# A change to a kernel

A Trainium2 kernel in raw Bass. Each change is traced through the code before it is run; then its result is given, and at the end why.

## The inputs

From the reference program:

~~~python
D_MODEL = 1024
BATCH = 1
SEQ = 256
DEPTH = 2
HEAD_DIM = 64
MLA_HEADS = 8
MLA_Q_RANK = 192
MLA_KV_RANK = 128
MLA_NOPE = 64
MLA_ROPE = 32
MLA_V = 64
ROPE_THETA = 10000.0
FOX_HEADS = 8
DSA_HEADS = 8
IDX_HEADS = 8
IDX_DIM = 32
DSA_MAX_TOPK = 256
N_BRANCH = 3
BRANCH_WIDTH = MLA_HEADS * MLA_V
D_FF = 2816
CONV_WIDTH = 3
Q_BLOCK = 128
LN_EPS = 1e-5
RMS_EPS = 1e-6
DEEPNORM_ALPHA = (2 * DEPTH) ** 0.25
DEEPNORM_BETA = (8 * DEPTH) ** -0.25
SPLIT_SIZES = (
    MLA_Q_RANK, MLA_KV_RANK, MLA_ROPE,
    FOX_HEADS * HEAD_DIM, FOX_HEADS * HEAD_DIM, FOX_HEADS * HEAD_DIM, FOX_HEADS,
    DSA_HEADS * HEAD_DIM, HEAD_DIM, HEAD_DIM,
    IDX_HEADS * IDX_DIM, IDX_DIM, IDX_HEADS,
    N_BRANCH * D_MODEL,
)
D_IN = sum(SPLIT_SIZES)
kernel_name = 'hybrid_mla_fox_dsa_deepnorm'
_drawn_inputs = setup_inputs
def setup_inputs(seed: int = 0) -> dict:
    key = jax.random.key(seed)
    ks = jax.random.split(key, 20)
    f32 = jnp.float32
    nrm = lambda k, shape, scale: jax.random.normal(k, shape, f32) * scale
    x = nrm(ks[0], (BATCH, SEQ, D_MODEL), 1.0)
    start = jax.random.randint(ks[1], (BATCH, 1), 0, 1024, dtype=jnp.int32)
    positions = start + jnp.arange(SEQ, dtype=jnp.int32)[None, :]
    w_in = nrm(ks[2], (DEPTH, D_MODEL, D_IN), D_MODEL ** -0.5)
    b_gate = nrm(ks[3], (DEPTH, N_BRANCH, D_MODEL), 0.02)
    b_forget = 1.0 + 3.0 * jax.random.uniform(ks[4], (DEPTH, FOX_HEADS), f32)
    mla_q_norm = 1.0 + nrm(ks[5], (DEPTH, MLA_Q_RANK), 0.02)
    mla_kv_norm = 1.0 + nrm(ks[6], (DEPTH, MLA_KV_RANK), 0.02)
    mla_w_uq = nrm(ks[7], (DEPTH, MLA_Q_RANK, MLA_HEADS * (MLA_NOPE + MLA_ROPE)), MLA_Q_RANK ** -0.5)
    mla_w_ukv = nrm(ks[8], (DEPTH, MLA_KV_RANK, MLA_HEADS * (MLA_NOPE + MLA_V)), MLA_KV_RANK ** -0.5)
    w_branch = nrm(ks[9], (DEPTH, N_BRANCH, BRANCH_WIDTH, D_MODEL), DEEPNORM_BETA * BRANCH_WIDTH ** -0.5)
    w_out = nrm(ks[10], (DEPTH, D_MODEL, D_MODEL), DEEPNORM_BETA * D_MODEL ** -0.5)
    ln1_g = 1.0 + nrm(ks[11], (DEPTH, D_MODEL), 0.02)
    ln1_b = nrm(ks[12], (DEPTH, D_MODEL), 0.02)
    ffn_w_up = nrm(ks[13], (DEPTH, D_MODEL, 2 * D_FF), D_MODEL ** -0.5)
    ffn_conv_w = nrm(ks[14], (DEPTH, CONV_WIDTH, D_FF), CONV_WIDTH ** -0.5)
    ffn_conv_b = nrm(ks[15], (DEPTH, D_FF), 0.02)
    ffn_w_down = nrm(ks[16], (DEPTH, D_FF, D_MODEL), DEEPNORM_BETA * D_FF ** -0.5)
    ln2_g = 1.0 + nrm(ks[17], (DEPTH, D_MODEL), 0.02)
    ln2_b = nrm(ks[18], (DEPTH, D_MODEL), 0.02)
    return {'x': x, 'positions': positions, 'w_in': w_in, 'b_gate': b_gate, 'b_forget': b_forget,
            'mla_q_norm': mla_q_norm, 'mla_kv_norm': mla_kv_norm, 'mla_w_uq': mla_w_uq, 'mla_w_ukv': mla_w_ukv,
            'w_branch': w_branch, 'w_out': w_out, 'ln1_g': ln1_g, 'ln1_b': ln1_b,
            'ffn_w_up': ffn_w_up, 'ffn_conv_w': ffn_conv_w, 'ffn_conv_b': ffn_conv_b, 'ffn_w_down': ffn_w_down,
            'ln2_g': ln2_g, 'ln2_b': ln2_b}
def setup_inputs(seed=0):
    import zlib
    import numpy as np
    out = dict(_drawn_inputs(seed))
    spreads = {}
    factors = {'b_gate': 8.0, 'mla_q_norm': 8.0, 'mla_kv_norm': 8.0, 'ffn_conv_b': 8.0}
    for name, (base, spread) in spreads.items():
        noise = np.random.default_rng([zlib.crc32(name.encode()), seed]).standard_normal(out[name].shape)
        drawn = base * np.exp(spread * noise) if base else spread * noise
        out[name] = __import__('jax').numpy.asarray(drawn.astype(out[name].dtype))
    for name, factor in factors.items():
        out[name] = (out[name] * factor).astype(out[name].dtype)
    return out
~~~

## The kernel

This version passes the check below. Parts that the changes do not touch are left out, as marked.

~~~python
from contextlib import ExitStack
import numpy as np
import concourse.bass as bass
from concourse import mybir
F32 = mybir.dt.float32
F32R = mybir.dt.float32r
BF16 = mybir.dt.bfloat16
I32 = mybir.dt.int32
ACT = mybir.ActivationFunctionType
ALU = mybir.AluOpType
AX = mybir.AxisListType
P = 128
T = 256
NT = T // P
DM = 1024
KD = DM // P
H = 8
NB = 3
HD = 64
ROPE = 32
HALF = ROPE // 2
QK = HD + ROPE
QR = 192
KVR = 128
IH, IDIM = 8, 32
DFF = 2816
FT = DFF // P
# ... lines 28 to 33 left out
OFFS = [sum(WIDTHS[:i]) for i in range(len(WIDTHS) + 1)]
(C_CQ, C_CKV, C_KR, C_FQ, C_FK, C_FV, C_FL, C_SQ, C_SK, C_SV, C_IQ, C_IK, C_IW, C_GATE, DIN) = OFFS
ZW = C_GATE
# ... lines 37 to 51 stand in the diff
assert NP % 2 == 0 and NP % RAW == 0
MASKED = -1e30
LOWEST = -3.0e38
TAKEN = -3.3e38
SLOTS = NB * H
# ... lines 57 to 59 left out
ODD.update({H * (b + 1) + LAG_V + (b < NB - 1) + t: ("turn", NT * b + t) for b in range(NB) for t in range(NT)})
ODD_ORDER = sorted(ODD)
ODD_NO = {s: i for i, s in enumerate(ODD_ORDER)}
# ... lines 63 to 69 stand in the diff
B_Z = ((0, 1), (2, 3), (0, 1), (2, 3), (0, 1), (6, 7))
B_KV = ((2, 3), (4, 5))
PER = dict(
    weights_hi=NP, weights_lo=NP, panel_used=NP,
    x_ready=4 * NT, x_turned=4 * NT, x_hi_ready=4 * NT, x_lo_ready=4 * NT,
# ... lines 75 to 81 stand in the diff
    odd_product=N_ODD, odd_job_read=N_ODD, outputs_lo_ready=NB * NT, index_head_added=6, index_masked=NT, selection_ready=1,
    proj_product=NB * KD * 3 // 4, proj_gated=NB * KD, merged_added=(NB - 1) * KD, merged_hi_ready=KD, merged_lo_ready=KD,
    residual_product=4, variances_ready=2 * NT, deviations_ready=2 * NT,
    conv_first_tap=FT, conv_ready=FT, gelu_ready=FT, hidden_ready=FT, hidden_hi_ready=FT, hidden_lo_ready=FT,
)
def build_program(nc, x, positions, w_in, b_gate, b_forget, q_norm, kv_norm, w_uq, w_ukv, w_branch, w_out,
                  ln1_g, ln1_b, w_up, conv_w, conv_b, w_down, ln2_g, ln2_b, out):
    ctx = ExitStack()
    with ctx:
        def sb(name, shape, dt=F32):
            return ctx.enter_context(nc.sbuf_tensor(name, shape, dt))
        def sem(name):
            return ctx.enter_context(nc.semaphore(name))
        s_weights_hi = sem("weights_hi")
        s_weights_lo = sem("weights_lo")
        s_panel_used = sem("panel_used")
        s_x_ready = sem("x_ready")
# ... lines 99 to 105 left out
        s_z_even_ready = sem("z_even_ready")
        s_z_odd_ready = sem("z_odd_ready")
# ... lines 108 to 114 left out
        s_mla_q_product = sem("mla_q_product")
        s_mla_q_ready = sem("mla_q_ready")
        s_rotated = sem("rotated")
        s_mla_kv_product = sem("mla_kv_product")
        s_mla_kv_even_ready = sem("mla_kv_even_ready")
        s_mla_kv_odd_ready = sem("mla_kv_odd_ready")
# ... lines 121 to 131 left out
        s_probs_ready = sem("probs_ready")
        s_probs_turned = sem("probs_turned")
        s_turned_probs_ready = sem("turned_probs_ready")
# ... lines 135 to 143 left out
        s_proj_gated = sem("proj_gated")
# ... lines 145 to 147 left out
        s_residual_product = sem("residual_product")
        s_variances_ready = sem("variances_ready")
        s_deviations_ready = sem("deviations_ready")
# ... lines 151 to 153 left out
        s_hidden_ready = sem("hidden_ready")
        s_hidden_hi_ready = sem("hidden_hi_ready")
# ... lines 156 to 162 stand in the diff
        s_setup = ctx.enter_context(nc.semaphore("setup_steps"))
        s_out = ctx.enter_context(nc.semaphore("outputs_stored"))
        BEFORE = dict(weights_lo=RAW)
        def at(name, l, count):
            return l * PER[name] + count + BEFORE.get(name, 0)
        ps = ctx.enter_context(nc.psum_tensor("ps", [P, 8, 512], F32))
        raw = sb("raw", [P, RAW, PANEL])
        w_hi = sb("w_hi", [P, 2, PANEL], F32R)
        w_lo = sb("w_lo", [P, 2, PANEL], F32R)
        x_tok = sb("x_tok", [P, NT, DM])
# ... lines 173 to 181 left out
        vecs = sb("vecs", [P, P])
# ... lines 183 to 185 left out
        eps = sb("eps", [P, 2])
        ot_hi = sb("ot_hi", [P, NB * 4, T], F32R)
        ot_lo = sb("ot_lo", [P, NB * 4, T], F32R)
        group = sb("group", [P, 4])
# ... lines 190 to 194 left out
        def sized(stack):
            return lambda name, shape, dt=F32: stack.enter_context(nc.sbuf_tensor(name, shape, dt))
        with ExitStack() as over:
            so = sized(over)
            mg_hi = so("mg_hi", [P, KD, T], F32R)
            mg_lo = so("mg_lo", [P, KD, T], F32R)
# ... lines 201 to 248 left out
        with ExitStack() as ffn:
# ... lines 250 to 255 left out
            res = sf("res", [P, NT, DM])
            ln_g = sf("ln_g", [P, DM])
            ln_b = sf("ln_b", [P, DM])
            stats = sf("stats", [P, NT, 2, 6])
            mv = sf("mv", [P, NT, 2])
            lnv = sf("lnv", [P, NT, 4])
        with ExitStack() as start:
            ss_ = sized(start)
            pos_row = ss_("pos_row", [P, T], I32)
            pos_col = ss_("pos_col", [P, NT], I32)
            pos_f = ss_("pos_f", [P, T])
            pos_c = ss_("pos_c", [P, NT])
            freq = ss_("freq", [P, HALF])
# ... lines 269 to 271 left out
        SPAN = (slice(0, P), slice(P, 3 * P))
# ... lines 273 to 288 left out
        def keys_values(c, t):
            src = ps[:, B_KV[c][t], :].rearrange("p (h n) -> p h n", n=2 * HD)
            k = k_tok[:, t, 4 * QK * c:4 * QK * (c + 1)].rearrange("p (h n) -> p h n", n=QK)
# ... lines 292 to 298 stand in the diff
        def weight_rows(w, l, r0, nr, c0, ncol):
            return w[bass.ds(l, 1), r0:r0 + nr, c0:c0 + ncol].rearrange("a (k p) n -> p (a k) n", p=P)
        def view(buf, slot, k, ncol, k0=0, nk=None):
            nk = k - k0 if nk is None else nk
            return buf[:, slot, 0:k * ncol].rearrange("p (k n) -> p k n", k=k)[:, k0:k0 + nk, :]
        def halves(l, p):
            s = p % RAW
            def cut(w, r0, k, c0, ncol):
                a = k // 2
                return [(view(raw, s, k, ncol, 0, a), weight_rows(w, l, r0, a * P, c0, ncol)),
                        (view(raw, s, k, ncol, a), weight_rows(w, l, r0 + a * P, (k - a) * P, c0, ncol))]
# ... lines 310 to 324 stand in the diff
                n, c = divmod(p - BR_AT, 2)
                wb = w_branch[bass.ds(l, 1), n].rearrange("a k n -> a k n")
                return [(view(raw, s, 4, 512, 2 * i, 2),
# ... lines 328 to 334 stand in the diff
            c, g = divmod(p - DOWN_AT, len(DOWN_K))
            return cut(w_down, P * sum(DOWN_K[:g]), DOWN_K[g], 512 * c, 512)
        def up_halves(l, s, f):
# ... lines 338 to 360 stand in the diff
                    for dst, src in halves(l, p):
                        sp.dma_start(dst, src).then_inc(loaded[p % RAW], 16)
            for t in range(NT):
                sp.wait_ge(s_x_ready, DEPTH * PER["x_ready"] + 2 * t + 2)
                sp.dma_start(out[0, P * t:P * t + P, :], x_tok[:, t, :]).then_inc(s_out, 16)
            sp.wait_ge(s_out, 16 * NT)
        @block.tensor
        def _(pe):
            def product(dst, a_hi, a_lo, b_hi, b_lo, first, last):
                pe.matmul(dst, a_hi, b_hi, start=first, stop=False)
                pe.matmul(dst, a_hi, b_lo, start=False, stop=False)
                return pe.matmul(dst, a_lo, b_hi, start=False, stop=last)
            def panel(l, p, k, ncol):
                pe.wait_ge(s_weights_lo, at("weights_lo", l, p + 1))
                return view(w_hi, p % 2, k, ncol), view(w_lo, p % 2, k, ncol)
            def by_token(l, p, k_of, nk, ncol, lhs, banks, first, last):
                whi, wlo = panel(l, p, nk, ncol)
                for t in range(NT):
                    tok = slice(P * t, P * t + P)
                    for k in range(nk):
                        kk = k_of + k
# ... lines 382 to 387 stand in the diff
                        pe.wait_ge(s_x_ready, at("x_ready", l, 4 * j + 2 * t + half + 1))
                        for k in range(KD // 2):
                            kk = KD // 2 * half + k
# ... lines 391 to 393 left out
            def z_panel(l, i, half):
                if half == 0 and 2 <= i <= 4:
                    pe.wait_ge(s_z_even_ready, at("z_even_ready", l, i - 1))
                    pe.wait_ge(s_z_odd_ready, at("z_odd_ready", l, i - 1))
                if half == 0 and i == 5:
                    pe.wait_ge(s_mla_q_ready, at("mla_q_ready", l, NT))
# ... lines 400 to 403 left out
                ins.then_inc(s_panel_used, 1)
            def latents(l):
                pe.wait_ge(s_latents_normed, at("latents_normed", l, 1))
                for t in range(NT):
                    pe.transpose(ps[:, B_LAT[0], P * t:P * t + P], cn[:, t, 0:P], ident[:])
# ... lines 409 to 442 stand in the diff
                if s % 2 == 0:
                    pe.wait_ge(s_weights_lo, at("weights_lo", l, p + 1))
                if s == 0:
                    pe.wait_ge(s_z_even_ready, at("z_even_ready", l, 5))
                    pe.wait_ge(s_z_odd_ready, at("z_odd_ready", l, 5))
                if s >= 2:
                    pe.wait_ge(s_gate_ready, at("gate_ready", l, s - 1))
                whi, wlo = view(w_hi, p % 2, KD, T), view(w_lo, p % 2, KD, T)
                cols = slice(P * (s % 2), P * (s % 2) + P)
# ... lines 452 to 548 left out
            def values(l, hh):
# ... lines 550 to 559 left out
                cols, buf = slice(HD * h, HD * h + HD), hh % 2
                pe.matmul(ps[:, B_O[0], cols], pts[:, buf, 0:P], v[0], start=True, stop=True)
                pe.matmul(ps[:, B_O[1], cols], pts[:, buf, P:T], v[0], start=True, stop=False)
                pe.matmul(ps[:, B_O[1], cols], pts[:, buf, T:3 * P], v[1], start=False, stop=True).then_inc(s_head_output, 1)
            def branch_panel(l, q):
                n, c = divmod(q, 2)
                whi, wlo = panel(l, BR_AT + q, 4, 512)
                if c == 0:
                    pe.wait_ge(s_outputs_lo_ready, at("outputs_lo_ready", l, NT * (n + 1)))
                for jj in range(4):
                    u = 8 * n + 4 * c + jj
                    if u == 0:
# ... lines 572 to 579 stand in the diff
                        ins = product(dst, whi[:, k, cols], wlo[:, k, cols], ot_hi[:, 4 * n + k, :],
                                      ot_lo[:, 4 * n + k, :], k == 0, k == 3)
                    if jj < 3:
                        ins.then_inc(s_proj_product, 1)
                ins.then_inc(s_panel_used, 1)
            def ffn_up(l, f, slot, first):
                pe.wait_ge(s_weights_lo, at("weights_lo", l, UP_AT + f + 1))
                if not first:
                    pe.wait_ge(s_hidden_ready, at("hidden_ready", l, f - 1))
                whi, wlo = view(w_hi, slot, KD, 2 * P), view(w_lo, slot, KD, 2 * P)
                for i in range(2):
                    for k in range(KD):
                        cols = slice(P * i, P * i + P)
# ... lines 593 to 596 left out
            with pe.Fori(0, DEPTH) as l:
                turn_x(l, 0)
                pe.wait_ge(s_vecs, 16 * N_VECS * (l + 1))
                pe.transpose(ps[:, 2, 0:P], vecs[:], ident[:]).then_inc(s_vectors_turned, 1)
# ... lines 601 to 606 left out
                latents(l)
# ... lines 608 to 620 stand in the diff
                    if s < SLOTS:
# ... lines 622 to 635 left out
                    if 0 <= s - SLOTS < 4:
# ... lines 637 to 670 stand in the diff
                        act.wait_ge(s_x_turned, at("x_turned", l, 4 * j + 2 * t + half + 1))
                        dst, src = x_half(t, half)
                        act.activation(xt_hi[dst], src, ACT.Copy).then_inc(s_x_hi_ready, 1)
            def z_out(l, i):
                act.wait_ge(s_z_product, at("z_product", l, i + 1))
                act.activation(z1[:, 0, ZC * i:ZC * i + ZC], ps[:, B_Z[i][0], 0:ZC], ACT.Copy).then_inc(s_z_even_ready, 1)
            def gate(l, s):
                if s % 2 == 1:
                    act.wait_ge(s_panel_used, at("panel_used", l, GATE_AT + s // 2 + 1))
# ... lines 680 to 718 left out
            def softmax_exp(l, hh):
# ... lines 720 to 723 left out
                for t in range(NT):
                    cols = SPAN[t]
# ... lines 726 to 761 left out
            def load_norm(l, g, b):
# ... lines 763 to 775 stand in the diff
                for p in range(GATE_AT):
# ... lines 777 to 779 left out
                    if p == 2:
                        act.wait_ge(s_latent_squares, at("latent_squares", l, 1))
                        act.activation(small[:, 4:6], small[:, 0:2], ACT.Sqrt, scale=1.0 / QR, bias=eps[:, 1:2])
                        act.activation(small[:, 6:8], small[:, 2:4], ACT.Sqrt, scale=1.0 / KVR,
                                           bias=eps[:, 1:2]).then_inc(s_latent_rms, 1)
                    if p == 4:
# ... lines 786 to 805 stand in the diff
                        act.drain()
# ... lines 807 to 850 left out
        @block.vector
# ... lines 852 to 860 stand in the diff
                        dve.wait_ge(s_x_hi_ready, at("x_hi_ready", l, 4 * j + 2 * t + half + 1))
                        dst, src = x_half(t, half)
                        dve.tensor_tensor(xt_lo[dst], src, xt_hi[dst].bitcast(F32), ALU.subtract)\
                           .then_inc(s_x_lo_ready, 1)
            def z_out(l, i):
                dve.wait_ge(s_panel_used, at("panel_used", l, Z_LAST[i] + 1))
                dve.tensor_copy(z1[:, 1, ZC * i:ZC * i + ZC], ps[:, B_Z[i][1], 0:ZC]).then_inc(s_z_odd_ready, 1)
            def rms_sums(l):
                dve.drain()
# ... lines 870 to 1011 left out
            def merged_lo(l, j):
                dve.wait_ge(s_merged_hi_ready, at("merged_hi_ready", l, j + 1))
                dve.scalar_tensor_tensor(mg_lo[:, j, :], merged[:, j, :], 0.5, mg_hi[:, j, :].bitcast(F32),
                                             ALU.mult, ALU.subtract).then_inc(s_merged_lo_ready, 1)
            def residual(l, j, c, t):
                cols = slice(512 * c, 512 * c + 512)
                dve.drain()
# ... lines 1019 to 1025 stand in the diff
                dve.drain()
                dve.bn_stats(stats[:, t, c, :], res[:, t, cols])
            def norm(l, j):
                for t in range(NT):
                    residual(l, j, 1, t)
                    dve.drain()
# ... lines 1032 to 1044 stand in the diff
                dve.wait_ge(s_conv_first_tap, at("conv_first_tap", l, f + 1))
                dve.scalar_tensor_tensor(cv[:, buf, 1:T], ps[:, buf, 0:T - 1], column(vec_t, V_CW + FT, f),
                                         cv[:, buf, 1:T], ALU.mult, ALU.add)
                dve.drain()
                dve.scalar_tensor_tensor(cv[:, buf, 2:T], ps[:, buf, 0:T - 2], column(vec_t, V_CW, f),
                                             cv[:, buf, 2:T], ALU.mult, ALU.add).then_inc(s_conv_ready, 1)
            def hidden(l, f, buf, first):
# ... lines 1052 to 1054 left out
                dve.tensor_tensor(hf[:, buf, :], ge[:, buf, :], ps[:, buf, T:2 * T], ALU.mult).then_inc(s_hidden_ready, 1)
            def hidden_lo(l, f, buf):
# ... lines 1057 to 1072 stand in the diff
            dve.tensor_copy(pos_c[:], pos_col[:])
            dve.drain()
# ... lines 1075 to 1077 left out
            dve.drain()
            dve.scalar_tensor_tensor(dist[:], dist[:], -1.0, dist[:], ALU.mult, ALU.max)
            dve.tensor_scalar(turns[:], ang[:], 1.0 / (2 * np.pi), ROUND, ALU.mult, ALU.add)
            dve.drain()
            dve.tensor_scalar(turns[:], turns[:], -ROUND, None, ALU.add)
            dve.drain()
            for part in TWO_PI:
                dve.scalar_tensor_tensor(ang[:], turns[:], -part, ang[:], ALU.mult, ALU.add)
                dve.drain()
            dve.tensor_scalar(angc[:], ang[:], np.pi / 2, None, ALU.add)
            dve.drain()
            dve.tensor_scalar(turns[:], angc[:], np.pi, -2 * np.pi, ALU.is_gt, ALU.mult)
            dve.drain()
            dve.tensor_tensor(angc[:], angc[:], turns[:], ALU.add)
# ... lines 1092 to 1107 stand in the diff
                        z_out(l, Z_LAST.index(p))
                    if p == 1:
                        rms_sums(l)
                    if p == 2:
                        rms_scale(l)
# ... lines 1113 to 1125 stand in the diff
                    if p == Z_AT[4][1] + 1:
                        log_forget(l)
                index_keys(l)
                for s in range(LAST_SLOT + 1):
# ... lines 1130 to 1150 left out
                    if 0 <= s - SLOTS < 4:
                        split_lo(l, BR_AT + s - SLOTS + 1)
                        merge(l, s - SLOTS)
                for q in (4, 5):
# ... lines 1155 to 1161 stand in the diff
                    if q == 2:
                        residual(l, 0, 0, 0)
# ... lines 1164 to 1169 stand in the diff
                        hidden(l, f - 1, (f - 1) % 2, f < 3)
                    if f >= 2:
# ... lines 1172 to 1185 left out
        def _(pool):
# ... lines 1187 to 1195 left out
                               pattern=[[1, P]], channel_multiplier=-1).then_inc(s_const, 1)
            pool.wait_ge(s_pool, 2)
# ... lines 1198 to 1205 stand in the diff
                for t in range(NT):
                    for dst, c, scale in ((fq_aug, C_FQ, HD ** -0.5), (fk_aug, C_FK, 1.0)):
# ... lines 1208 to 1219 left out
                for u in range(KD, NB * KD):
                    pool.wait_ge(s_proj_gated, at("proj_gated", l, u + 1))
                    if u >= 2 * KD:
# ... lines 1223 to 1228 stand in the diff
def kernel(**inputs):
    import concourse.bacc as bacc
# ... lines 1231 to 1237 left out
~~~

## The check

Each version is built for the chip and then run in the instruction-level simulator with its race detector on. The run must end, and the outputs must be finite and agree with the reference within bounds. A version can fail by a data race, a semaphore race, a deadlock, NaN or inf, wrong values, a read of memory that it has not written, or a refusal by the build. The simulator fills memory that was never written with NaN and refuses most reads of bytes that still belong to an earlier tile.

## Change 1, to the kernel above

~~~diff
--- before.py
+++ after.py
@@ -37,15 +37,15 @@
 NZ = 6
 ZC = ZW // NZ
 PANEL = 2048
-Z_AT = [(0, 1), (2, 3), (4, 5), (6, 8), (10, 12), (14, 15)]
-UQ_AT, UKV_AT = (7, 9), (11, 13)
+Z_AT = [(0, 1), (2, 3), (4, 5), (6, 8), (9, 11), (12, 13)]
+UQ_AT, UKV_AT = 7, 10
 Z_LAST = [b for _, b in Z_AT]
-GATE_AT = 16
+GATE_AT = 14
 BR_AT = GATE_AT + NB * KD // 2
 OUT_AT = BR_AT + 2 * NB
 UP_AT = OUT_AT + 4
 DOWN_AT = UP_AT + FT
-DOWN_K = [4, 4, 4, 4, 3, 3]
+DOWN_K = [4, 3, 3, 3, 3, 3, 3]
 NP = DOWN_AT + 2 * len(DOWN_K)
 NGATED = 4
 RAW = 3
@@ -63,7 +63,7 @@
 N_ODD = len(ODD)
 LAST_SLOT = max(ODD_ORDER)
 B_GATE, B_S, B_PT, B_QK, B_ODD, B_O = (0, 1), 2, 3, 4, 5, (6, 7)
-B_PROJ = (0, 1, 4)
+B_PROJ = [(0, 1, 4)[u % 3] for u in range(KD)] + [(2, 3, 0, 1, 4)[u % 5] for u in range((NB - 1) * KD)]
 B_R = ((2, 3), (0, 1))
 B_X = ((4, 5), (6, 7))
 B_LAT = (4, 5)
@@ -75,7 +75,7 @@
     vectors_turned=1, vectors_ready=1, gate_bias_ready=1,
     z_product=NZ, z_even_ready=NZ, z_odd_ready=NZ,
     latent_squares=1, latent_rms=1, latents_normed=1, latents_turned=1, latents_scaled=1, latents_hi=1, latents_lo=1,
-    mla_q_product=1, mla_q_ready=NT, rotated=1, mla_kv_product=2, mla_kv_even_ready=2, mla_kv_odd_ready=2,
+    mla_q_product=1, mla_q_ready=NT, rotated=1, mla_kv_product=3, mla_kv_even_ready=2, mla_kv_odd_ready=2,
     forget_logits_ready=1, forget_logs_ready=1, log_forgets_ready=1, index_keys_copied=1, decay_operands_ready=1,
     gate_product=SLOTS // 2, gate_ready=SLOTS, head_turned=SLOTS, head_ready=SLOTS,
     scores_ready=SLOTS, maxima_ready=SLOTS, probs_ready=SLOTS, probs_turned=SLOTS, turned_probs_ready=SLOTS, head_output=SLOTS, outputs_normed=NB,
@@ -156,7 +156,7 @@
         s_hidden_lo_ready = sem("hidden_lo_ready")
         loaded = [ctx.enter_context(nc.semaphore(f"w_loaded{i}")) for i in range(RAW)]
         s_in = ctx.enter_context(nc.semaphore("inputs_loaded"))
-        s_x_in = ctx.enter_context(nc.semaphore("x_loaded"))
+        s_x_in = [ctx.enter_context(nc.semaphore(f"x_loaded{t}")) for t in range(NT)]
         s_vecs = ctx.enter_context(nc.semaphore("vectors_loaded"))
         s_gb = ctx.enter_context(nc.semaphore("norm_vectors_loaded"))
         s_const = ctx.enter_context(nc.semaphore("constants_ready"))
@@ -292,7 +292,7 @@
             v = v_tok[:, t, 4 * HD * c:4 * HD * (c + 1)].rearrange("p (h n) -> p h n", n=HD)
             return k[:, :, 0:HD], src[:, :, 0:HD], v, src[:, :, HD:2 * HD]
         def proj_psum(u):
-            return ps[:, B_PROJ[u % len(B_PROJ)], 0:T]
+            return ps[:, B_PROJ[u], 0:T]
         inv_freq = (np.float32(THETA) ** (-np.arange(HALF, dtype=np.float32) / np.float32(HALF))).astype(np.float32)
         def loaded_count(l, p):
             return 32 * (l * (NP // RAW) + p // RAW + 1)
@@ -310,15 +310,13 @@
             for i, at in enumerate(Z_AT):
                 if p in at:
                     return cut(w_in, 512 * at.index(p), 4, ZC * i, ZC)
-            if p in UQ_AT:
-                nr = P if p == UQ_AT[0] else QR - P
-                r0 = P * UQ_AT.index(p)
-                return [(raw[0:nr, s, c:c + 384],
-                         w_uq[bass.ds(l, 1), r0:r0 + nr, c:c + 384].rearrange("a p n -> p (a n)")) for c in (0, 384)]
-            if p in UKV_AT:
-                c0 = 512 * UKV_AT.index(p)
-                return [(raw[:, s, c:c + 256],
-                         w_ukv[bass.ds(l, 1), :, c0 + c:c0 + c + 256].rearrange("a p n -> p (a n)")) for c in (0, 256)]
+            if p == UQ_AT:
+                return [(raw[0:n, s, c:c + H * QK],
+                         w_uq[bass.ds(l, 1), r:r + n, :].rearrange("a p n -> p (a n)"))
+                        for n, r, c in ((P, 0, 0), (QR - P, P, H * QK))]
+            if p == UKV_AT:
+                return [(raw[:, s, c:c + 512],
+                         w_ukv[bass.ds(l, 1), :, c:c + 512].rearrange("a p n -> p (a n)")) for c in (0, 512)]
             if p < BR_AT:
                 return cut(w_in, 0, KD, C_GATE + T * (p - GATE_AT), 256)
             if p < OUT_AT:
@@ -328,7 +326,7 @@
                          wb[:, 256 * i:256 * i + 256, 512 * c:512 * c + 512].rearrange("a (k p) n -> p (a k) n", p=P))
                         for i in range(2)]
             if p < UP_AT:
-                kh, c = divmod(p - OUT_AT, 2)
+                c, kh = divmod(p - OUT_AT, 2)
                 return cut(w_out, 512 * kh, 4, 512 * c, 512)
             if p < DOWN_AT:
                 return up_halves(l, s, p - UP_AT)
@@ -338,23 +336,21 @@
             return [(view(raw, s, KD, 2 * P)[:, :, P * i:P * i + P],
                      w_up[bass.ds(l, 1), :, bass.ds(f * P + DFF * i, P)].rearrange("a (k p) n -> p (a k) n", p=P))
                     for i in range(2)]
-        def panel_extent(p):
+        def panel_extents(p):
             if any(p in at for at in Z_AT):
-                return P, 4 * ZC
-            if p in UQ_AT:
-                return (P if p == UQ_AT[0] else QR - P), H * QK
-            if p in UKV_AT:
-                return P, 512
+                return [(P, slice(0, 4 * ZC))]
+            if p == UQ_AT:
+                return [(P, slice(0, H * QK)), (QR - P, slice(H * QK, 2 * H * QK))]
+            if p == UKV_AT:
+                return [(P, slice(0, 1024))]
             if p >= DOWN_AT:
-                return P, 512 * DOWN_K[(p - DOWN_AT) % len(DOWN_K)]
-            return P, PANEL
+                return [(P, slice(0, 512 * DOWN_K[(p - DOWN_AT) % len(DOWN_K)]))]
+            return [(P, slice(0, PANEL))]
         block = ctx.enter_context(nc.Block())
         @block.sync
         def _(sp):
-            sp.dma_start(pos_row[:], positions.partition_broadcast(P)).then_inc(s_in, 16)
-            sp.dma_start(pos_col[:], positions.rearrange("a (t p) -> p (a t)", p=P),
-                         allow_slow_non_contiguous=True).then_inc(s_in, 16)
-            sp.dma_start(x_tok[:], x[0].rearrange("(t p) d -> p t d", p=P)).then_inc(s_x_in, 16)
+            for t in range(NT):
+                sp.dma_start(x_tok[:, t, :], x[0, P * t:P * t + P, :]).then_inc(s_x_in[t], 16)
             with sp.Fori(0, DEPTH) as l:
                 for p in range(NP):
                     sp.wait_ge(s_weights_lo, at("weights_lo", l, p - RAW + 1))
@@ -382,6 +378,21 @@
                         ins = product(ps[:, banks[t], 0:ncol], lhs[0][:, kk, tok], lhs[1][:, kk, tok],
                                       whi[:, k, :], wlo[:, k, :], first and k == 0, last and k == nk - 1)
                     yield t, ins
+            def last_two_panels(l, p, k_of, nk, lhs, first):
+                for t in range(NT):
+                    tok = slice(P * t, P * t + P)
+                    for i in range(2):
+                        if t == 0:
+                            pe.wait_ge(s_weights_lo, at("weights_lo", l, p + i + 1))
+                        whi, wlo = view(w_hi, (p + i) % 2, nk[i], 512), view(w_lo, (p + i) % 2, nk[i], 512)
+                        for k in range(nk[i]):
+                            ins = product(ps[:, B_R[1][t], :], lhs[0][:, k_of[i] + k, tok], lhs[1][:, k_of[i] + k, tok],
+                                          whi[:, k, :], wlo[:, k, :], first and i == 0 and k == 0,
+                                          i == 1 and k == nk[i] - 1)
+                        if t == 1:
+                            ins.then_inc(s_panel_used, 1)
+                        elif i == 1:
+                            ins.then_inc(s_residual_product, 1)
             def turn_x(l, j):
                 for t in range(NT):
                     for half in range(2):
@@ -409,34 +420,35 @@
                     pe.transpose(ps[:, B_LAT[0], T + P * t:T + P * t + P], cn[:, t, QR:QR + KVR], ident[:])
                     ins = pe.transpose(ps[0:QR - P, B_LAT[1], P * t:P * t + P], cn[:, t, P:QR], ident[:])
                 ins.then_inc(s_latents_turned, 1)
-            def mla_queries(l, half):
-                n, kk = ((P, 0), (QR - P, 2))[half]
-                p = UQ_AT[half]
+            def mla_queries(l):
+                p, s = UQ_AT, UQ_AT % 2
                 pe.wait_ge(s_latents_lo, at("latents_lo", l, 1))
                 pe.wait_ge(s_weights_lo, at("weights_lo", l, p + 1))
                 for t in range(NT):
                     tok = slice(P * t, P * t + P)
                     for c in range(2):
-                        cols = slice(384 * c, 384 * c + 384)
-                        ins = product(ps[:, 4 + 2 * t + c, 0:384], c_hi[0:n, kk, tok], c_lo[0:n, kk, tok],
-                                      w_hi[0:n, p % 2, cols], w_lo[0:n, p % 2, cols], half == 0, half == 1)
-                    if half == 1 and t == 0:
+                        for half, (n, kk) in enumerate(((P, 0), (QR - P, 2))):
+                            cols = slice(H * QK * half + 384 * c, H * QK * half + 384 * c + 384)
+                            ins = product(ps[:, 4 + 2 * t + c, 0:384], c_hi[0:n, kk, tok], c_lo[0:n, kk, tok],
+                                          w_hi[0:n, s, cols], w_lo[0:n, s, cols], half == 0, half == 1)
+                    if t == 0:
                         ins.then_inc(s_mla_q_product, 1)
                 ins.then_inc(s_panel_used, 1)
-            def mla_keys(l, c):
-                p = UKV_AT[c]
-                if c == 0:
-                    pe.wait_ge(s_z_even_ready, at("z_even_ready", l, 4))
-                    pe.wait_ge(s_z_odd_ready, at("z_odd_ready", l, 4))
-                else:
-                    pe.wait_ge(s_mla_q_ready, at("mla_q_ready", l, 1))
+            def mla_keys(l):
+                p = UKV_AT
+                pe.wait_ge(s_z_even_ready, at("z_even_ready", l, 4))
+                pe.wait_ge(s_z_odd_ready, at("z_odd_ready", l, 4))
                 pe.wait_ge(s_weights_lo, at("weights_lo", l, p + 1))
-                for t in range(NT):
-                    tok = slice(P * t, P * t + P)
-                    ins = product(ps[:, B_KV[c][t], :], c_hi[:, 1, tok], c_lo[:, 1, tok],
-                                  w_hi[:, p % 2, 0:512], w_lo[:, p % 2, 0:512], True, True)
-                    if t == 0:
-                        ins.then_inc(s_mla_kv_product, 1)
+                for c in range(2):
+                    if c == 1:
+                        pe.wait_ge(s_mla_q_ready, at("mla_q_ready", l, 1))
+                    for t in range(NT):
+                        tok = slice(P * t, P * t + P)
+                        cols = slice(512 * c, 512 * c + 512)
+                        ins = product(ps[:, B_KV[c][t], :], c_hi[:, 1, tok], c_lo[:, 1, tok],
+                                      w_hi[:, p % 2, cols], w_lo[:, p % 2, cols], True, True)
+                        if c == 0 or t == 0:
+                            ins.then_inc(s_mla_kv_product, 1)
                 ins.then_inc(s_panel_used, 1)
             def gate_tile(l, s):
                 p = GATE_AT + s // 2
@@ -572,8 +584,13 @@
                         pe.wait_ge(s_gate_ready, at("gate_ready", l, SLOTS))
                     if u == 2:
                         pe.wait_ge(s_head_ready, at("head_ready", l, SLOTS))
-                    if u >= len(B_PROJ):
-                        pe.wait_ge(s_proj_gated, at("proj_gated", l, u - len(B_PROJ) + 1))
+                    if u == KD:
+                        pe.wait_ge(s_probs_ready, at("probs_ready", l, SLOTS))
+                    if u == KD + 1:
+                        pe.wait_ge(s_turned_probs_ready, at("turned_probs_ready", l, SLOTS))
+                    before = [v for v in range(u) if B_PROJ[v] == B_PROJ[u]]
+                    if before:
+                        pe.wait_ge(s_proj_gated, at("proj_gated", l, before[-1] + 1))
                     dst = proj_psum(u)
                     for k in range(4):
                         cols = slice(P * jj, P * jj + P)
@@ -608,13 +625,11 @@
                 z_panel(l, 2, 0)
                 z_panel(l, 2, 1)
                 z_panel(l, 3, 0)
-                mla_queries(l, 0)
+                mla_queries(l)
                 z_panel(l, 3, 1)
-                mla_queries(l, 1)
                 z_panel(l, 4, 0)
-                mla_keys(l, 0)
+                mla_keys(l)
                 z_panel(l, 4, 1)
-                mla_keys(l, 1)
                 z_panel(l, 5, 0)
                 z_panel(l, 5, 1)
                 for s in range(LAST_SLOT + 1):
@@ -637,34 +652,38 @@
                         branch_panel(l, s - SLOTS)
                 branch_panel(l, 4)
                 branch_panel(l, 5)
-                for q in range(4):
-                    kh, c = divmod(q, 2)
+                for kh in range(2):
                     pe.wait_ge(s_merged_lo_ready, at("merged_lo_ready", l, 4 * kh + 4))
-                    for t, ins in by_token(l, OUT_AT + q, 4 * kh, 4, 512, (mg_hi, mg_lo), B_R[c], kh == 0, kh == 1):
+                    for t, ins in by_token(l, OUT_AT + kh, 4 * kh, 4, 512, (mg_hi, mg_lo), B_R[0], kh == 0, kh == 1):
                         if kh == 1 and t == 0:
                             ins.then_inc(s_residual_product, 1)
                     ins.then_inc(s_panel_used, 1)
+                last_two_panels(l, OUT_AT + 2, (0, 4), (4, 4), (mg_hi, mg_lo), True)
                 turn_x(l, 1)
                 pe.wait_ge(s_x_lo_ready, at("x_lo_ready", l, 8))
                 for f in range(FT):
                     ffn_up(l, f, (UP_AT + f) % 2, f < 2)
+                ng = len(DOWN_K)
                 for c in range(2):
-                    for g, nk in enumerate(DOWN_K):
-                        k0 = sum(DOWN_K[:g])
-                        pe.wait_ge(s_hidden_lo_ready, at("hidden_lo_ready", l, FT if c else k0 + nk))
-                        for t, ins in by_token(l, DOWN_AT + 6 * c + g, k0, nk, 512, (ht_hi, ht_lo), B_R[c],
-                                               g == 0, g == len(DOWN_K) - 1):
-                            if g == len(DOWN_K) - 1 and t == 0:
+                    for g in range(ng if c == 0 else ng - 2):
+                        k0, nk = sum(DOWN_K[:g]), DOWN_K[g]
+                        if c == 0:
+                            pe.wait_ge(s_hidden_lo_ready, at("hidden_lo_ready", l, k0 + nk))
+                        for t, ins in by_token(l, DOWN_AT + ng * c + g, k0, nk, 512, (ht_hi, ht_lo), B_R[c],
+                                               g == 0, g == ng - 1):
+                            if g == ng - 1 and t == 0:
                                 ins.then_inc(s_residual_product, 1)
                         ins.then_inc(s_panel_used, 1)
+                last_two_panels(l, NP - 2, (FT - sum(DOWN_K[-2:]), FT - DOWN_K[-1]), DOWN_K[-2:], (ht_hi, ht_lo), False)
         @block.scalar
         def _(act):
             def split_hi(l, p):
                 act.wait_ge(loaded[p % RAW], loaded_count(l, p))
                 if p >= 2:
                     act.wait_ge(s_panel_used, at("panel_used", l, p - 1))
-                n, ncol = panel_extent(p)
-                act.activation(w_hi[0:n, p % 2, 0:ncol], raw[0:n, p % RAW, 0:ncol], ACT.Copy).then_inc(s_weights_hi, 1)
+                for n, cols in panel_extents(p):
+                    ins = act.activation(w_hi[0:n, p % 2, cols], raw[0:n, p % RAW, cols], ACT.Copy)
+                ins.then_inc(s_weights_hi, 1)
             def x_hi(l, j):
                 for t in range(NT):
                     for half in range(2):
@@ -763,13 +782,21 @@
                 one = bass.ds(l, 1)
                 act.dma_start(ln_g[:], g[one].rearrange("a d -> (a d)").partition_broadcast(P)).then_inc(s_gb, 16)
                 act.dma_start(ln_b[:], b[one].rearrange("a d -> (a d)").partition_broadcast(P)).then_inc(s_gb, 16)
+            act.dma_start(pos_row[:], positions.partition_broadcast(P)).then_inc(s_in, 16)
+            act.dma_start(pos_col[:], positions.rearrange("a (t p) -> p (a t)", p=P),
+                          allow_slow_non_contiguous=True).then_inc(s_in, 16)
+            act.wait_ge(s_setup, 1)
+            for t in range(NT):
+                act.wait_ge(s_x_in[t], 16)
+                for half in range(2):
+                    act.activation(lnv[:, t, half:half + 1], eps[:, 0:1], ACT.Copy).then_inc(s_x_ready, 1)
             act.wait_ge(s_setup, 2)
             act.activation(sin[:], ang[:], ACT.Sin)
             act.activation(cos[:], angc[:], ACT.Sin).then_inc(s_trig, 1)
             with act.Fori(0, DEPTH) as l:
                 load_vectors(l)
+                x_hi(l, 0)
                 split_hi(l, 0)
-                x_hi(l, 0)
                 act.wait_ge(s_vectors_turned, at("vectors_turned", l, 1))
                 act.activation(vec_t[:], ps[:, 2, 0:P], ACT.Copy).then_inc(s_vectors_ready, 1)
                 act.wait_ge(s_gate_bias_ready, at("gate_bias_ready", l, 1))
@@ -786,20 +813,20 @@
                         act.wait_ge(s_latents_scaled, at("latents_scaled", l, 1))
                         act.activation(c_hi[:, 0:2, :], c_f[:, 0:2, :], ACT.Copy)
                         act.activation(c_hi[0:QR - P, 2, :], c_f[0:QR - P, 2, :], ACT.Copy).then_inc(s_latents_hi, 1)
-                    if p == UQ_AT[1]:
+                    if p == UQ_AT:
                         for t in range(NT):
                             if t == 1:
-                                act.wait_ge(s_panel_used, at("panel_used", l, UQ_AT[1] + 1))
+                                act.wait_ge(s_panel_used, at("panel_used", l, UQ_AT + 1))
                             else:
                                 act.wait_ge(s_mla_q_product, at("mla_q_product", l, 1))
                             act.activation(q_tok[:, t, :].rearrange("p (c n) -> p c n", c=2),
                                                ps[:, 4 + 2 * t:6 + 2 * t, 0:384], ACT.Copy, scale=QK ** -0.5).then_inc(s_mla_q_ready, 1)
-                    if p in UKV_AT:
-                        c = UKV_AT.index(p)
-                        act.wait_ge(s_mla_kv_product, at("mla_kv_product", l, c + 1))
-                        kd, ks, vd, vs = keys_values(c, 0)
-                        act.activation(kd, ks, ACT.Copy)
-                        act.activation(vd, vs, ACT.Copy).then_inc(s_mla_kv_even_ready, 1)
+                    if p == UKV_AT:
+                        for c in range(2):
+                            act.wait_ge(s_mla_kv_product, at("mla_kv_product", l, 2 * c + 1))
+                            kd, ks, vd, vs = keys_values(c, 0)
+                            act.activation(kd, ks, ACT.Copy)
+                            act.activation(vd, vs, ACT.Copy).then_inc(s_mla_kv_even_ready, 1)
                     if p == Z_AT[4][1] + 1:
                         act.wait_ge(s_forget_logits_ready, at("forget_logits_ready", l, 1))
                         act.activation(fe[:], fe[:], ACT.Exp)
@@ -852,9 +879,10 @@
         def _(dve):
             def split_lo(l, p):
                 dve.wait_ge(s_weights_hi, at("weights_hi", l, p + 1))
-                n, ncol = panel_extent(p)
-                dve.tensor_tensor(w_lo[0:n, p % 2, 0:ncol], raw[0:n, p % RAW, 0:ncol],
-                                      w_hi[0:n, p % 2, 0:ncol].bitcast(F32), ALU.subtract).then_inc(s_weights_lo, 1)
+                for n, cols in panel_extents(p):
+                    ins = dve.tensor_tensor(w_lo[0:n, p % 2, cols], raw[0:n, p % RAW, cols],
+                                            w_hi[0:n, p % 2, cols].bitcast(F32), ALU.subtract)
+                ins.then_inc(s_weights_lo, 1)
             def x_lo(l, j):
                 for t in range(NT):
                     for half in range(2):
@@ -1019,7 +1047,7 @@
                 if t == 0:
                     dve.wait_ge(s_residual_product, at("residual_product", l, 2 * j + c + 1))
                 else:
-                    p = DOWN_AT + len(DOWN_K) * (c + 1) - 1 if j else OUT_AT + 2 + c
+                    p = DOWN_AT + len(DOWN_K) * (c + 1) - 1 if j else OUT_AT + 2 * c + 1
                     dve.wait_ge(s_panel_used, at("panel_used", l, p + 1))
                 dve.scalar_tensor_tensor(res[:, t, cols], x_tok[:, t, cols], ALPHA, ps[:, B_R[c][t], :],
                                          ALU.mult, ALU.add)
@@ -1032,13 +1060,14 @@
                     dve.bn_aggr(mv[:, t, :], stats[:, t, :, :]).then_inc(s_variances_ready, 1)
                     dve.drain()
                     dve.wait_ge(s_gb, 16 * (4 * l + 2 * j + 2))
-                    dve.scalar_tensor_tensor(res[:, t, :], res[:, t, :], mv[:, t, 0:1], ln_g[:],
-                                             ALU.subtract, ALU.mult)
-                    dve.wait_ge(s_deviations_ready, at("deviations_ready", l, NT * j + t + 1))
-                    dve.reciprocal(lnv[:, t, 1:2], lnv[:, t, 0:1])
-                    dve.drain()
                     for half in range(2):
                         cols = slice(512 * half, 512 * half + 512)
+                        dve.scalar_tensor_tensor(res[:, t, cols], res[:, t, cols], mv[:, t, 0:1], ln_g[:, cols],
+                                                 ALU.subtract, ALU.mult)
+                        if half == 0:
+                            dve.wait_ge(s_deviations_ready, at("deviations_ready", l, NT * j + t + 1))
+                            dve.reciprocal(lnv[:, t, 1:2], lnv[:, t, 0:1])
+                        dve.drain()
                         dve.scalar_tensor_tensor(x_tok[:, t, cols], res[:, t, cols], lnv[:, t, 1:2], ln_b[:, cols],
                                                  ALU.mult, ALU.add).then_inc(s_x_ready, 1)
             def conv_rest(l, f, buf):
@@ -1057,16 +1086,17 @@
                 dve.wait_ge(s_hidden_hi_ready, at("hidden_hi_ready", l, f + 1))
                 dve.tensor_tensor(tile_at(ht_lo, f), hf[:, buf, :], tile_at(ht_hi, f).bitcast(F32),
                                       ALU.subtract).then_inc(s_hidden_lo_ready, 1)
-            dve.memset(vecs[:], 0.0).then_inc(s_setup, 1)
-            dve.memset(group[:], 0.0)
             dve.memset(eps[:, 0:1], LN_EPS)
             dve.memset(eps[:, 1:2], RMS_EPS)
+            dve.memset(group[:], 0.0)
+            dve.memset(vecs[:], 0.0)
             dve.drain()
             for j in range(4):
                 dve.memset(group[IDIM * j:IDIM * j + IDIM, j:j + 1], 1.0).then_inc(s_const, 1)
             for i in range(RAW):
-                dve.memset(lnv[:, 0, i:i + 1], 0.0).then_inc(s_weights_lo, 1)
-            for j in range(HALF):
+                dve.memset(mv[:, i // 2, i % 2:i % 2 + 1], 0.0).then_inc(s_weights_lo, 1)
+            dve.memset(freq[:, 0:1], float(inv_freq[0])).then_inc(s_setup, 1)
+            for j in range(1, HALF):
                 dve.memset(freq[:, j:j + 1], float(inv_freq[j]))
             dve.wait_ge(s_in, 32)
             dve.tensor_copy(pos_f[:], pos_row[:])
@@ -1092,16 +1122,13 @@
             dve.drain()
             dve.tensor_scalar(ang[:], ang[:], PI_BELOW, -PI_BELOW, ALU.min, ALU.max)
             dve.tensor_scalar(angc[:], angc[:], PI_BELOW, -PI_BELOW, ALU.min, ALU.max).then_inc(s_setup, 1)
-            dve.wait_ge(s_x_in, 16)
-            for i in range(4):
-                dve.memset(lnv[:, 1, i:i + 1], 0.0).then_inc(s_x_ready, 1)
             dve.wait_ge(s_trig, 1)
             dve.wait_ge(s_const, N_CONST)
             with dve.Fori(0, DEPTH) as l:
-                split_lo(l, 0)
                 x_lo(l, 0)
                 dve.wait_ge(s_vectors_ready, at("vectors_ready", l, 1))
                 dve.tensor_scalar(bg2[:], vec_t[:, V_BG:V_BG + NB * KD], 0.5, None, ALU.mult).then_inc(s_gate_bias_ready, 1)
+                dve.wait_ge(s_weights_lo, at("weights_lo", l, 1))
                 for p in range(GATE_AT):
                     split_lo(l, p + 1)
                     if p in Z_LAST:
@@ -1113,13 +1140,15 @@
                     if p == 4:
                         latent_gain(l)
                         latent_lo(l)
-                    if p in UKV_AT:
-                        c = UKV_AT.index(p)
-                        dve.wait_ge(s_panel_used, at("panel_used", l, p + 1))
-                        kd, ks, vd, vs = keys_values(c, 1)
-                        dve.tensor_copy(kd, ks)
-                        dve.tensor_copy(vd, vs).then_inc(s_mla_kv_odd_ready, 1)
-                    if p == UKV_AT[1]:
+                    if p == UKV_AT:
+                        for c in range(2):
+                            if c == 0:
+                                dve.wait_ge(s_mla_kv_product, at("mla_kv_product", l, 2))
+                            else:
+                                dve.wait_ge(s_panel_used, at("panel_used", l, p + 1))
+                            kd, ks, vd, vs = keys_values(c, 1)
+                            dve.tensor_copy(kd, ks)
+                            dve.tensor_copy(vd, vs).then_inc(s_mla_kv_odd_ready, 1)
                         rope(l)
                     if p == Z_AT[4][1]:
                         forget_logits(l)
@@ -1155,7 +1184,8 @@
                     split_lo(l, BR_AT + q + 1)
                     merge(l, q)
                 for q in range(4):
-                    split_lo(l, OUT_AT + q + 1)
+                    if q < 3:
+                        split_lo(l, OUT_AT + q + 1)
                     if q == 0:
                         for j in range(KD // 2, KD):
                             merged_lo(l, j)
@@ -1164,6 +1194,7 @@
                         residual(l, 0, 0, 1)
                 norm(l, 0)
                 x_lo(l, 1)
+                dve.wait_ge(s_weights_lo, at("weights_lo", l, UP_AT + 1))
                 for f in range(FT):
                     split_lo(l, UP_AT + f + 1)
                     if f >= 1:
@@ -1198,8 +1229,15 @@
             pool.tensor_copy(ident_b[:], ident[:]).then_inc(s_const, 1)
             def take_wait():
                 pool.tensor_tensor(waited[:], group[:, 0:1], group[:, 0:1], ALU.mult)
+            def split_lo(l, p):
+                pool.wait_ge(s_weights_hi, at("weights_hi", l, p + 1))
+                [(n, cols)] = panel_extents(p)
+                pool.tensor_tensor(w_lo[:, p % 2, cols], raw[:, p % RAW, cols], w_hi[:, p % 2, cols].bitcast(F32),
+                                   ALU.subtract).then_inc(s_weights_lo, 1)
             pool.wait_ge(s_const, N_CONST)
+            pool.wait_ge(s_weights_lo, RAW)
             with pool.Fori(0, DEPTH) as l:
+                split_lo(l, 0)
                 pool.wait_ge(s_z_even_ready, at("z_even_ready", l, 3))
                 pool.wait_ge(s_z_odd_ready, at("z_odd_ready", l, 3))
                 take_wait()
@@ -1223,6 +1261,7 @@
                         pool.wait_ge(s_merged_added, at("merged_added", l, u - 2 * KD + 1))
                     pool.tensor_tensor(merged[:, u % KD, :], merged[:, u % KD, :], gated[:, u % NGATED, :],
                                        ALU.add).then_inc(s_merged_added, 1)
+                split_lo(l, UP_AT)
     return nc
 _ARGS = ["x", "positions", "w_in", "b_gate", "b_forget", "mla_q_norm", "mla_kv_norm", "mla_w_uq", "mla_w_ukv",
          "w_branch", "w_out", "ln1_g", "ln1_b", "ffn_w_up", "ffn_conv_w", "ffn_conv_b", "ffn_w_down", "ln2_g", "ln2_b"]
~~~

### Trace

1. The hunks in order.
- Constants: `Z_AT`, `UQ_AT=7`, `UKV_AT=10`, `GATE_AT=14`, a seven-entry `DOWN_K`. `B_PROJ` becomes a 24-entry list reaching banks 2 and 3. `mla_kv_product=3`.
- `s_x_in` becomes a list of two.
- Panels: UQ and UKV each become one panel, the w_out order becomes `c, kh`, and `panel_extents` returns a list.
- SP loads x in two DMAs. ACT loads the positions.
- PE: `last_two_panels`, merged `mla_queries` and `mla_keys`, new waits in `branch_panel`, new out and down loops.
- ACT: two-extent `split_hi`, four initial `s_x_ready` increments through `lnv`, `x_hi` before `split_hi(l, 0)`, merged UQ and UKV blocks.
- DVE: two-extent `split_lo`, norm by halves, setup memsets into `mv`, panels 0 and `UP_AT` dropped.
- Pool: `split_lo` for panels 0 and `UP_AT`.

2. Panel numbers. BR_AT=14+12=26, OUT_AT=32, UP_AT=36, DOWN_AT=58, NP=58+14=72. 72 is even and divisible by 3, so the assert and slot parities hold. `DOWN_K` sums to 4+18=22=FT. PE order is z2 4,5; z3 6; UQ 7; z3 8; z4 9; UKV 10; z4 11; z5 12,13, exactly `Z_AT`.

3. Are the packed UQ bytes written? DMA fills raw[0:128, 0:768] and raw[0:64, 768:1536]. The extents are the same, and PE reads `H * QK * half + 384 * c` on 0:n. 1536 < 2048. UKV fills 1024 columns, all split. The increment rides the last instruction of an in-order engine, covering both extents.

4. MLA PSUM. Queries write banks 4 to 7, one 384-column group each, start on half 0 and stop on half 1; `latents_lo` precedes them. Keys c=0 write banks 2,3 after z3 was copied out (`z_even_ready`, `z_odd_ready` 4). Keys c=1 write 4,5 after `mla_q_ready` 1, the copy of banks 4,5. z5 uses 6,7 after `mla_q_ready` NT. Increments: two at c=0, one at c=1, t=0, hence 3 per layer. ACT waits 1 and 3, DVE waits 2 and then `panel_used` 11. No reader shares a bank with a running write.

5. Can that part deadlock? The PE key wait needs z_out(3), which follows panel 8. ACT passes its p=7 waits because PE needs only panel 7's halves, already split at p=6, by the pattern DVE shows (ACT's split line is left out). At p=10, panel 11's split needs panels up to 9 used; they are. The DVE wait for 11 panels needs only `mla_q_ready` 1 and panel 10. It advances.

6. `s_weights_lo` now has increments from DVE and Pool. Could a Pool increment overtake a DVE one?
- Layer 0, panel 0: Pool waits RAW=3 first, and DVE waits 4 before panel 1.
- Panel 36: Pool waits `weights_hi` 37. ACT's `split_hi(36)` waits `panel_used` 35, so panel 34 is used. PE increments for 34 in `last_two_panels` at t=1, after t=0 waited on weights 34 and 35. DVE's increment for 35 is therefore earlier. DVE then waits `at("weights_lo", l, UP_AT + 1)` before panel 37.
- Layer 1, panel 0: `split_hi(1,0)` has no `panel_used` wait, but now stands after `x_hi(l, 0)`. That needs transposes gated on `x_ready` 9 to 12, incremented by DVE after its layer 0 splits, and queued on PE behind panels 70 and 71. So w slot 0 is free and the count is 75. No race is open here.

7. Is the Pool operand legal? All three operands are in SBUF, each core reads and writes its own partitions, and both panels give one extent of 128 partitions, so `[(n, cols)]` unpacks.

8. `last_two_panels`, w_out. Panels 34,35 use slots 0,1. At t=0 both are read, at t=1 each is released. `split_hi(35)` needs only panel 33, so both can become ready. Banks 0,1 get start at i=0,k=0 and stop at the end. c-major panels agree with `(0, 4)` and columns 512. `residual_product` reaches 2 at t=0, and t=1 waits panel OUT_AT+2c+1. For down, k starts 16 and 19, `first` is False after g=0 set the flag, and counts reach 3 and 4. c=1 drops its hidden wait, but c=0, g=6 waited 19+3=22.

9. New projection banks. u=8..23 take 2,3,0,1,4,2,3,0,1,4,2,3,0,1,4,2. u=10 waits for u=6, u=11 for 7, u=12 for 5: last users of the same bank. u=8 waits all `probs_ready` (bank 2 scores), u=9 all `turned_probs_ready` (bank 3). Could these waits block PE before it issues the last transposes? `branch_panel(l, 2)` runs at slot 26. The lags are left out; the printed lines do not show a block.

10. The last projection, u=23, is in bank 2, and w_out kh=0 writes bank 2 at once. What orders DVE's gating read before it? Panel 32's split precedes `merge(l, 5)`, so the weight wait does not. The wait `merged_lo_ready` 4 remains. The printed loop issues only j=4..7 at q=0; j=0..3 come from left-out lines. If `merged_lo(3)` follows the gating of u=23 on DVE, the order holds; if it stands before, it is a bank conflict. The deciding lines are not printed. Bank 3 (u=19) is gated in `merge(l, 4)`. Banks 0,1 (u=20,21) are covered, since panel 34's split follows `merge(l, 5)`.

11. Setup. `s_setup` 1 now follows the eps memsets and a drain, so ACT reads written eps. The positions DMAs are issued before ACT's wait, so DVE's `s_in` 32 is reachable. `vecs` is cleared before setup 1, and its DMA follows setup 2. ACT gives `x_ready` 1 to 4 after each `s_x_in[t]`; DVE's fifth needs PE past count 4. Final counts are 18 and 20 against 4+16=20. `mv` takes columns (0,0),(0,1),(1,0), in range, and is rewritten by `bn_aggr` before use.

12. Norm by halves. `res` half 0 is scaled, the reciprocal written, then a drain, then `x_tok`; half 1 drains again. The last reads of `ln_g` and `ln_b` still precede the fourth `x_ready`. Deviations depend only on variances. No hazard appears.

13. Weighing. Counts, slots and release order agree wherever printed, and the two-engine semaphore is chained. The riskiest new access is the kh=0 write of bank 2 after u=23, resting on `pe.wait_ge(s_merged_lo_ready, ...4 * kh + 4)`, whose DVE placement is unseen; next is the slot-26 wait on turned probabilities. The forecast is a pass, with a bank 2 race as the main alternative.

Verdict before the run: it passes the check (chance of passing: 75 in 100).

### Result

The version passed the check.

## Why change 1 passed

A near version failed with a semaphore race:

~~~text
SemaphoreRace: Activation (I-4711) waits for semaphore $166 x_loaded >= 16, which can be met by SP (I-52) (incremented it to 16) and also by SP (I-53) (incremented it to 32): on hardware the wait may pass after either.
~~~

From that version to this one:

~~~diff
--- before.py
+++ after.py
@@ -157,5 +157,5 @@
         loaded = [ctx.enter_context(nc.semaphore(f"w_loaded{i}")) for i in range(RAW)]
         s_in = ctx.enter_context(nc.semaphore("inputs_loaded"))
-        s_x_in = ctx.enter_context(nc.semaphore("x_loaded"))
+        s_x_in = [ctx.enter_context(nc.semaphore(f"x_loaded{t}")) for t in range(NT)]
         s_vecs = ctx.enter_context(nc.semaphore("vectors_loaded"))
         s_gb = ctx.enter_context(nc.semaphore("norm_vectors_loaded"))
@@ -351,5 +351,5 @@
         def _(sp):
             for t in range(NT):
-                sp.dma_start(x_tok[:, t, :], x[0, P * t:P * t + P, :]).then_inc(s_x_in, 16)
+                sp.dma_start(x_tok[:, t, :], x[0, P * t:P * t + P, :]).then_inc(s_x_in[t], 16)
             with sp.Fori(0, DEPTH) as l:
                 for p in range(NP):
@@ -788,5 +788,5 @@
             act.wait_ge(s_setup, 1)
             for t in range(NT):
-                act.wait_ge(s_x_in, 16 * (t + 1))
+                act.wait_ge(s_x_in[t], 16)
                 for half in range(2):
                     act.activation(lnv[:, t, half:half + 1], eps[:, 0:1], ACT.Copy).then_inc(s_x_ready, 1)
~~~

The easiest place to break is the split of the x load. SP now issues two DMAs with no wait between them, one per half of `x_tok`. ACT turns each arrival into `s_x_ready` increments, which gate PE's `turn_x` transposes.

What keeps this right is `s_x_in[t]`. Each semaphore receives one DMA's 16, once, outside the layer loop, so `act.wait_ge(s_x_in[t], 16)` can be met only by the whole of load t.

The near version differs only in the three places that use this semaphore. It put both DMAs on one `x_loaded` and waited `16 * (t + 1)`. The message names the pair: the wait `>= 16` can be met by SP I-52 or SP I-53.

The deciding rule is on the Trainium skill's DMA page and agrees with the message. DMAs can complete out of order, each through up to 16 separate +1 steps, so two in flight on one semaphore can fill a count of 16 before the first has landed. The page asks for one semaphore per in-flight slot. On a chip, the near version could let PE transpose stale rows of `x_tok[:, 0, :]` (not run).

The shared `s_weights_lo` stays ordered as step 6 traces it: by `pool.wait_ge(s_weights_lo, RAW)` at the start, by the PE releases that ACT's `split_hi` and `x_hi` wait for, and by DVE's waits at counts `at("weights_lo", l, 1)` and `at("weights_lo", l, UP_AT + 1)`.

The trace in hindsight. The forecast was right.

Step 11 comes nearest the deciding place: it counts `s_x_ready` "after each `s_x_in[t]`". It does not ask why two semaphores are needed, so the most fragile line was passed without its rule. Step 6 does close the other semaphore risk: DVE and Pool both increment `s_weights_lo`, and the counts 3, 4, 37 and 75 recount correctly.

Steps 9 and 10 rested on left-out lines: the slot lags and the place of `merged_lo` for j=0 to 3. The pass shows no deadlock at slot 26 and no reported bank 2 conflict after u=23 in the simulator. It does not show which unseen line gives the order, and it settles nothing about the chip. Step 5 also leaned on ACT's unprinted split line.

To carry over. When one load is split into several DMAs issued without a wait between them, check that each has its own completion semaphore wherever a wait must tell them apart. A cumulative count on a semaphore that they share, short of their total, does not say which DMA landed.
